# A change to a kernel

A Trainium2 kernel in Tile for eight cores. Each change is traced through the code before it is run; then its result is given, and at the end why.

## The inputs

From the reference program:

~~~python
D_MODEL = 1024
BATCH = 1
SEQ = 1024
DEPTH = 2
GRID_W = 64
CTX_LEN = 256
Q_BLOCK = 128
ROPE_THETA = 10000.0
EPS = 1e-6
N_EVEN = (DEPTH + 1) // 2
N_ODD = DEPTH // 2
A_HEADS = 8
A_Q_LORA = 256
A_KV_LORA = 128
A_NOPE = 64
A_ROPE = 32
A_QK = A_NOPE + A_ROPE
A_V = 64
A_WIDTH = A_HEADS * A_V
B_HEADS = 4
B_D = 64
B_V = 2 * B_D
B_WIDTH = B_HEADS * B_V
E_SIZES = (A_Q_LORA, A_KV_LORA, A_ROPE, A_WIDTH,
           2 * B_HEADS * B_D, 2 * B_HEADS * B_D, B_WIDTH, B_WIDTH)
E_IN = sum(E_SIZES)
E_MIX = A_WIDTH + B_WIDTH
C_HEADS = 8
C_KV_HEADS = 2
C_HD = 128
C_WIDTH = C_HEADS * C_HD
O_SIZES = (C_WIDTH, C_KV_HEADS * C_HD, C_KV_HEADS * C_HD, C_WIDTH)
O_IN = sum(O_SIZES)
kernel_name = 'hybrid_mla_diff_gqa_prefix_trunk'
_drawn_inputs = setup_float32
def setup_float32(seed: int = 0) -> dict:
    key = jax.random.key(0)
    ks = iter(jax.random.split(key, 40))
    def nrm(shape, scale):
        return jax.random.normal(next(ks), shape, jnp.float32) * scale
    def gain(shape):
        return 1.0 + nrm(shape, 0.05)
    D = D_MODEL
    NE, NO = N_EVEN, N_ODD
    inputs = {}
    inputs['x'] = nrm((BATCH, SEQ, D), 1.0)
    inputs['c'] = nrm((BATCH, D), 1.0)
    inputs['ctx'] = nrm((BATCH, CTX_LEN, D), 1.0)
    inputs['c_ctx'] = nrm((D,), 1.0)
    inputs['e_norm_g'] = gain((NE, D))
    inputs['e_w_mod'] = nrm((NE, D, 3 * D), 0.5 * D ** -0.5)
    inputs['e_b_mod'] = nrm((NE, 3 * D), 0.02)
    inputs['e_w_in'] = nrm((NE, D, E_IN), D ** -0.5)
    inputs['a_g_cq'] = gain((NE, A_Q_LORA))
    inputs['a_w_uq'] = nrm((NE, A_Q_LORA, A_HEADS * A_QK), A_Q_LORA ** -0.5)
    inputs['a_g_ckv'] = gain((NE, A_KV_LORA))
    inputs['a_w_ukv'] = nrm((NE, A_KV_LORA, A_HEADS * (A_NOPE + A_V)), A_KV_LORA ** -0.5)
    inputs['a_g_qn'] = gain((NE, A_QK))
    inputs['a_g_kn'] = gain((NE, A_QK))
    inputs['b_g_qn'] = gain((NE, B_D))
    inputs['b_g_kn'] = gain((NE, B_D))
    inputs['b_lam_q1'] = nrm((NE, B_D), 0.1)
    inputs['b_lam_k1'] = nrm((NE, B_D), 0.1)
    inputs['b_lam_q2'] = nrm((NE, B_D), 0.1)
    inputs['b_lam_k2'] = nrm((NE, B_D), 0.1)
    inputs['b_g_out'] = gain((NE, B_V))
    inputs['e_w_out'] = nrm((NE, E_MIX, D), E_MIX ** -0.5)
    inputs['o_norm_g'] = gain((NO, D))
    inputs['o_w_mod'] = nrm((NO, D, 3 * D), 0.5 * D ** -0.5)
    inputs['o_b_mod'] = nrm((NO, 3 * D), 0.02)
    inputs['o_w_in'] = nrm((NO, D, O_IN), D ** -0.5)
    inputs['c_g_qn'] = gain((NO, C_HD))
    inputs['c_g_kn'] = gain((NO, C_HD))
    inputs['o_w_out'] = nrm((NO, C_WIDTH, D), C_WIDTH ** -0.5)
    return inputs
def setup_float32(seed=0):
    import zlib
    import numpy as np
    out = dict(_drawn_inputs(seed))
    spreads = {}
    factors = {'ctx': 4.675,
     'e_norm_g': 8.0,
     'e_b_mod': 4.424,
     'a_g_cq': 8.0,
     'a_w_uq': 5.027,
     'a_g_ckv': 8.0,
     'a_g_qn': 8.0,
     'a_g_kn': 8.0,
     'b_g_qn': 8.0,
     'b_g_kn': 8.0,
     'b_lam_q1': 8.0,
     'b_lam_q2': 8.0,
     'b_lam_k2': 8.0,
     'b_g_out': 8.0,
     'o_norm_g': 8.0,
     'o_b_mod': 8.0,
     'c_g_qn': 8.0,
     'c_g_kn': 8.0}
    for name, (base, spread) in spreads.items():
        noise = np.random.default_rng([zlib.crc32(name.encode()), seed]).standard_normal(out[name].shape)
        drawn = base * np.exp(spread * noise) if base else spread * noise
        out[name] = __import__('jax').numpy.asarray(drawn.astype(out[name].dtype))
    for name, factor in factors.items():
        out[name] = (out[name] * factor).astype(out[name].dtype)
    return out
def setup_inputs():
    return {k: jnp.asarray(v).astype(jnp.bfloat16) for k, v in setup_float32(0).items()}
~~~

## The kernel

This version passes the check below. Parts that the changes do not touch are left out, as marked.

~~~python
import math
from contextlib import ExitStack
import numpy as np
from concourse import bass, masks, mybir
from concourse.libnrt import PhysicalAddress, get_dma_mask_from_physical, logical_to_physical_core_id
F = mybir.dt.float32
FR = mybir.dt.float32r
H = mybir.dt.float16
BF = mybir.dt.bfloat16
ACT = mybir.ActivationFunctionType
OP = mybir.AluOpType
AX = mybir.AxisListType
RG = [list(range(8))]
EPS = 1e-6
GRID_W = 64
LAM_INIT = 0.8 - 0.6 * math.exp(-0.3 * 0)
def input_shard_spec():
    ax = ("core_a", "core_b", "hbm")
    return {
        "x": (None, ax, None),
        "ctx": (None, ax, None),
        "e_w_mod": (None, None, ax),
        "o_w_mod": (None, None, ax),
        "e_b_mod": (None, ax),
        "o_b_mod": (None, ax),
    }
def _angles(dim):
    n = dim // 4
    inv = 10000.0 ** (-np.arange(n, dtype=np.float64) / n)
    t = np.arange(1024)
    return np.concatenate([(t // GRID_W)[:, None] * inv, (t % GRID_W)[:, None] * inv], -1)
def _slot_tables(dim):
    half = dim // 2
    a = np.zeros((128, 10, half))
    a[:, 2:, :] = _angles(dim).reshape(8, 128, half).transpose(1, 0, 2)
    return np.stack([np.cos(a), np.sin(a)], 1).astype(np.float32).reshape(128, -1)
def kernel(tc, ins, outs):
# ... lines 38 to 47 left out
    with tc.sbuf_pool(name="main", bufs=1) as sp, tc.sbuf_pool(name="arena", bufs=1) as ar, tc.sbuf_pool(name="rot", bufs=2) as rot, ExitStack() as stack:
        TAGS = {
# ... lines 50 to 55 left out
        OFFS = {
# ... lines 57 to 63 left out
        def T(shape, dt, name, pool=sp, tag=None):
            key = tag or name
            if key in OFFS:
                return ar.tile(shape, dt, name=name, tag=name, offset=OFFS[key])
            return pool.tile(shape, dt, name=name, tag=TAGS.get(key, key))
        PSP = {}
# ... lines 70 to 72 left out
        def S_tile():
            return PSP["S"].tile([128, 1024], F, name="S", tag="S")
        def T_tile(dt=F):
            return PSP["T"].tile([128, 512 if dt is F else 1024], dt, name="T", tag="T")
        def after(later, earlier):
            tc.add_manual_dep(
                later.ins,
                earlier.ins.name,
                mybir.DependencyInfo(mybir.DependencyClass.Sync, mybir.DependencyReason.DATA),
                reason="keep the DMA queues free for the exchange",
            )
# ... lines 84 to 87 left out
        def vec_rows(dst, row, key, n, eng=sy):
            src = ins[key]
            src = src[0, :] if len(src.shape) == 2 else src[:]
            eng.dma_start(out=dst[row : row + n, :], in_=src.rearrange("(k p) -> k p", p=128))
# ... lines 92 to 111 left out
        SM = {}
# ... lines 113 to 130 left out
            def put(gate_, *pairs):
                for o_, i_ in pairs:
                    after(sy.dma_start(out=o_, in_=i_), gate_)
# ... lines 134 to 148 left out
        def gate_loads(gate):
            after(sy.dma_start(out=wgate[:, :, 0:512], in_=winsrc[:, :, 416:928]), gate)
            after(sy.dma_start(out=wgate[:, :, 512:1024], in_=winsrc[:, :, 2464:2976]), gate)
# ... lines 152 to 168 left out
        def rsqrt_mean(dst, ss, n):
            p = ss.shape[0]
            a.activation(dst, ss, ACT.Ln, bias=epst[0:p, :], scale=1.0 / n)
            a.activation(dst, dst, ACT.Exp, scale=-0.5)
        def silu_parts(dst, src, tmp):
            a.activation(tmp, src, ACT.Exp, scale=-1.0)
            v.tensor_scalar(tmp, tmp, 1e18, 1.0, OP.min, OP.add)
            a.activation(tmp, tmp, ACT.Ln)
            a.activation(tmp, tmp, ACT.Exp, scale=-1.0)
            v.tensor_tensor(dst, src, tmp, OP.mult)
# ... lines 179 to 217 left out
        def scale_shift(l):
            gn = gT[:, 8 * l : 8 * l + 8].unsqueeze(2).broadcast_to([128, 8, 2])
            v.scalar_tensor_tensor(am[l][:], mall[l][:, 8:16, :], 1.0, gn, OP.add, OP.mult)
            return am[l]
# ... lines 222 to 225 left out
        REG = ((0, 0, 128), (1, 128, 160))
        def keep_busy(n, w):
            busy = T_tile()
            for _ in range(n):
                te.matmul(busy[:, 0:384], w[:, 0:128], w[:, 0:384], start=True, stop=True)
# ... lines 231 to 248 left out
        KG = ((0, 3), (3, 3), (6, 2))
        def turned(dst, src, dhl, p, k):
            for i, dg_ in enumerate(dhl):
                te.matmul(dst, src[:, k * 128 : (k + 1) * 128], dg_[0:p, 0:p], start=(i == 0), stop=(i == 1))
# ... lines 253 to 263 left out
        def shifted(src, k0, n, w, t0, t1):
            ks = slice(k0, k0 + n)
            d = hf[:, ks, t0:t1]
            v.tensor_tensor(d, src, am0[:, ks, w : w + 1].broadcast_to([128, n, t1 - t0]), OP.mult)
            v.tensor_tensor(d, d, mall[0][:, ks, w : w + 1].broadcast_to([128, n, t1 - t0]), OP.add)
            a.copy(hhi[:, ks, t0:t1], d)
        def low_part(eng, ks, t0, t1):
            eng.tensor_tensor(hlo[:, ks, t0:t1], hf[:, ks, t0:t1], hhi[:, ks, t0:t1], OP.subtract)
# ... lines 272 to 278 left out
        def SV(key, lo=0, hi=None):
            o, n = SM[key]
            return sm[:, o + lo : o + (n if hi is None else hi)]
        def proj(ps, w, precise, lat=True, tp=None):
            parts = (hhi, hlo) if precise else (hhi,)
            for i, hp in enumerate(parts):
                for k in range(8):
                    lhs = hp[:, k, 0:128] if lat else hp[:, k, 128:160]
                    te.matmul(
                        ps, lhs, w(k), start=(k == 0 and i == 0), stop=(k == 7 and i == len(parts) - 1),
                        tile_position=tp,
                    )
        def W(c0, c1):
            return lambda k: win[:, k, c0:c1]
        XB = T([128, 8, 128], F, "XB")
        XA = T([128, 8, 192], F, "XA")
        XV = T([128, 8, 194], H, "XV")
# ... lines 296 to 301 left out
        RA = T([128, 10, 192], F, "RA")
        RV = T([128, 10, 194], H, "RV")
# ... lines 304 to 334 left out
        def rope_tables(name, cs, nslot, half, keys, lo, eng=v):
            n = len(keys)
            C = T([128, nslot, n, 2 * half], F, "C" + name)
# ... lines 338 to 353 left out
        CB, SB = rope_tables(
            "B", (csB[:, 0], csB[:, 1]), 10, 32, (("b_g_qn", 64**-0.5), ("b_g_kn", 1.0)), 0
        )
        GN = T([128, 64], F, "GN")
# ... lines 358 to 374 left out
        RB = T([128, 10, 128], F, "RB")
        gate_loads(to_heads(XB, xb, RB))
        CA, SA = rope_tables(
# ... lines 378 to 418 left out
        def sum_squares(R, d, name):
            src = R[:].rearrange("p s (w d) -> p (s w) d", d=d)
            sq = T([128, 20, d], F, "sq" + name, tag="sqh")
            sq_ = a.activation(sq[:], src, ACT.Square)
            ss = T([128, 20], F, "ss" + name)
            return sq, ss, sq_
        def sum_reduce(sq, ss):
            return v.reduce_sum(out=ss[:], in_=sq, axis=AX.X)
        def inv_rms(ss, d, name):
            rs = T([128, 20], F, "rs" + name)
            rsqrt_mean(rs[:], ss[:], d)
            return rs[:].rearrange("p (s w) -> p s w", w=2)
        def rope(eng, src, C, Sn, half, tmp, dst):
            eng.tensor_tensor(tmp[:, :, 0:half], src[:, :, half : 2 * half], Sn[:, :, 0:half], OP.mult)
            eng.tensor_tensor(tmp[:, :, half:], src[:, :, 0:half], Sn[:, :, half:], OP.mult)
            eng.tensor_tensor(src, src, C, OP.mult)
            eng.tensor_tensor(dst, src, tmp, OP.add)
# ... lines 436 to 460 left out
        def take(gen, n=10**6):
            for _ in range(n):
                if next(gen, StopIteration) is StopIteration:
                    return
        GL = T([128, 1024], H, "GL")
        GC = T([32, 1024], H, "GC")
# ... lines 467 to 510 left out
        def gates_done():
            for G_, t, p in ((GL, gt, 128), (GC, gtc, 32)):
                if p == 32:
                    v.tensor_scalar(t[:], t[:], 1e18, 1.0, OP.min, OP.add)
                    yield
                    for j in range(2):
                        js = slice(j * 512, (j + 1) * 512)
                        a.activation(t[:, js], t[:, js], ACT.Ln)
                        a.activation(t[:, js], t[:, js], ACT.Exp, scale=-1.0)
                        yield
                g.tensor_tensor(G_[:], G_[:], t[:], OP.mult)
                gv = G_[:, 512:1024].rearrange("p (h d) -> p h d", h=4)
                g.tensor_tensor(gv, gv, gout[0:p].unsqueeze(1).broadcast_to([p, 4, 128]), OP.mult)
                yield
        gt_ = gates()
        take(gt_, 1)
        for i in range(2):
            a.copy(xv_[:, i:8:2, 65:193], c0c[96:128, :].rearrange("p (s d) -> p s d", s=4))
            a.copy(XV[:, i:8:2, 65:193], clv[:].rearrange("p (s d) -> p s d", s=4))
        take(gt_, 1)
        QB = T([128, 10, 128], F, "QB", tag="Qc")
        KB = T([128, 10, 128], F, "KB", tag="Kc")
# ... lines 533 to 588 left out
        for _ in transposed(QB, qTB, idf, F):
            pass
        take(gt_, 1)
        for _ in transposed(KB, kTB, idf, F):
            pass
        OB = T([128, 10, 128], H, "OB")
        OA = T([128, 10, 64], H, "OA")
        nb = [0]
        BATCHES = ((range(0, 2), 2), (range(2, 6), 10), (range(6, 10), 10))
        def row_max(qT, kT, d, b):
# ... lines 599 to 602 left out
            def qk(o, s_, c0, n):
                te.matmul(o, qT[0:d, s_ * 128 : (s_ + 1) * 128], kT[0:d, c0 : c0 + n], start=True, stop=True)
            if nk == 10:
                for i, s_ in enumerate(slots):
                    S = S_tile()
# ... lines 608 to 611 left out
            S = S_tile()
            for i, s_ in enumerate(slots):
                qk(S[:, i * 256 : (i + 1) * 256], s_, 0, 256)
            v.reduce_max(
                out=nmp[:, 1, 0:ns], in_=S[:, 0 : ns * 256].rearrange("p (s k) -> p s k", s=ns), axis=AX.X, negate=True
            )
            if nk == 10:
                v.tensor_tensor(nmx[:, 0:ns], nmp[:, 0, 0:ns], nmp[:, 1, 0:ns], OP.min)
            else:
                v.tensor_copy(nmx[:, 0:ns], nmp[:, 1, 0:ns])
            yield
            mr = T_tile()
            for i in range(ns):
                te.matmul(
                    mr[d : d + 1, i * 128 : (i + 1) * 128], nmx[:, i : i + 1], idb[:], start=True, stop=True,
                    tile_position=(0, d),
                )
            n = ns * 128
            a.copy(qT[d : d + 1, slots[0] * 128 : slots[0] * 128 + n], mr[d : d + 1, 0:n])
            yield
        def values(PT, slots, nk, v0, width, dst):
            per = 2 if width == 128 else 4
            for i0 in range(0, len(slots), per):
                m = min(per, len(slots) - i0)
                O = T_tile()
                Ov = O[:, 0 : m * (width + 1)].rearrange("p (s d) -> p s d", s=m)
                for i in range(m):
                    for k in range(nk):
                        te.matmul(
                            Ov[:, i, :], PT[k][:, (i0 + i) * 128 : (i0 + i + 1) * 128], RV[:, k, v0 : v0 + width + 1],
                            start=(k == 0), stop=(k == nk - 1),
                        )
                        yield
                rz = T([128, 4], F, "rz4", rot)
                v.reciprocal(rz[:, 0:m], Ov[:, :, width])
                for i in range(m):
                    a.activation(dst[:, slots[0] + i0 + i, :], Ov[:, i, 0:width], ACT.Copy, scale=rz[:, i : i + 1])
                yield
        def weave(main, side, ratio):
            acc = 0.0
            for _ in main:
                acc += ratio
                take(side, int(acc))
                acc -= int(acc)
        def chain(*gens):
            for x_ in gens:
                for _ in x_:
                    yield
        nPT = [0]
        def soft_values(passes, v0, width, dst):
            pv = iter(())
            for slots, nk in BATCHES:
                if nPT[0] % 3 == 2:
                    parts = [T([128, 5, 512], H, f"PT2{c}", tag=tag) for c, tag in (("l", "RB"), ("h", "CB"))]
                    PT = [parts[k // 5][:, k % 5, :] for k in range(10)]
                else:
                    whole = T([128, 10, 512], H, f"PT{nPT[0] % 3}")
                    PT = [whole[:, k, :] for k in range(10)]
                nPT[0] += 1
                q0, n = slots[0] * 128, len(slots) * 128
                for k in range(nk):
                    st = T_tile()
                    for i, (qT, kT) in enumerate(passes):
                        te.matmul(
                            st[:, 0:n], kT[:, k * 128 : (k + 1) * 128], qT[:, q0 : q0 + n],
                            start=(i == 0), stop=(i == len(passes) - 1),
                        )
                    a.activation(PT[k][:, 0:n], st[:, 0:n], ACT.Exp)
                    if k:
                        take(pv, 5)
                    yield
                take(pv)
                pv = values(PT, slots, nk, v0, width, dst)
            while next(pv, StopIteration) is not StopIteration:
                take(pv, 5)
                yield
        ROB = T([128, 8, 128], H, "ROB")
        ROA = T([128, 8, 64], H, "ROA")
        rob = T([32, 8, 128], H, "rob")
        roa = T([32, 8, 64], H, "roa")
        def to_tokens(src, lat, cx):
            with tc.collective(replica_groups=RG, shared_outs=[lat[:], cx[:]], sems=1) as cc:
                i1 = cc.remote_dma_broadcast_einops(
                    lat[:], src[:, 2:10, :], remote_sem=cc.sems[0], rearrange="R p S f -> S p R f"
                )
                i2 = cc.remote_dma_broadcast_einops(
                    cx[:],
                    src[:, 0:2, :],
                    remote_sem=cc.sems[0],
                    rearrange="R (S p) t f -> S (t p) R f", sizes={"t": 2},
                )
                cc.wait_inc(cc.sems[0], i1 + i2, acquire=[lat[:], cx[:]])
        wmod[1] = T([128, 8, 384], BF, "wmod1")
        w1src = ins["o_w_in"][0].rearrange("(k p) c -> p k c", p=128)
        wout = T([128, 8, 1024], BF, "wout")
        win1 = T([128, 8, 1952], BF, "win1", tag="win")
        win1g = T([128, 8, 1024], BF, "win1g")
        def load(gate, *pairs):
            for o_, i_ in pairs:
                after(sy.dma_start(out=o_, in_=i_), gate)
        def win1_load(gate, c0, c1):
            load(gate, (win1[:, :, c0:c1], w1src[:, :, c0:c1]))
        qTA = T([128, 1280], FR, "qTA")
        kTA = T([128, 1280], FR, "kTA")
        def prologue_a():
            sqA, ssA, _ = sum_squares(RA, 96, "A")
            yield
            g.tensor_tensor(sqA[:, :, 0:48], sqA[:, :, 0:48], sqA[:, :, 48:96], OP.add)
            yield
            sum_reduce(sqA[:, :, 0:48], ssA)
            rsA = inv_rms(ssA, 96, "A")
            yield
            QA = T([128, 10, 128], F, "QA", tag="Qc")
            KA = T([128, 10, 128], F, "KA", tag="Kc")
            tmpA = T([128, 10, 2, 32], F, "tmpA", tag="sqh")
            q, k = RA[:, :, 0:96], RA[:, :, 96:192]
            g.tensor_tensor(KA[:, :, 0:96], k, rsA[:, :, 1:2].broadcast_to([128, 10, 96]), OP.mult)
            g.memset(KA[:, :, 96:97], 1.0)
            v.tensor_tensor(QA[:, :, 0:96], q, rsA[:, :, 0:1].broadcast_to([128, 10, 96]), OP.mult)
            yield
            rope(g, KA[:, :, 64:96], CA[:, :, 1, :], SA[:, :, 1, :], 16, tmpA[:, :, 1, :], KA[:, :, 64:96])
            g.tensor_copy(KA[:, :, 97:128], KA[:, :, 65:96])
            rope(v, QA[:, :, 64:96], CA[:, :, 0, :], SA[:, :, 0, :], 16, tmpA[:, :, 0, :], QA[:, :, 64:96])
            yield
            a.copy(rnd[:, :, 64:96], QA[:, :, 64:96])
            v.tensor_tensor(QA[:, :, 96:128], QA[:, :, 64:96], rndf[:, :, 64:96], OP.subtract)
            yield
            yield from transposed(KA, kTA, idf, F)
            yield from transposed(QA, qTA, idf, F, gnt)
        def maxes(rows):
            last = None
            for r, n in zip(rows, (1, 5, 5)):
                for i in range(n):
                    take(r, 1)
                    if i == 0 and last:
                        take(last)
                    yield
                last = r
            take(last)
            yield
        def max_b(b):
            return row_max(qTB, kTB, 64, b)
        def max_a(b):
            return row_max(qTA, kTA, 96, b)
        soft_b = soft_values([(qTB, kTB)], 65, 128, OB)
        soft_a = soft_values([(qTA, kTA)], 0, 64, OA)
        win1_load(rv_sent, 1024, 1536)
        win1_load(rv_sent, 0, 512)
        win1_load(rv_sent, 512, 1024)
        yT = T([128, 8, 160], H, "yT")
        TOK = ((128, ROB, ROA, GL, 0), (32, rob, roa, GC, 128))
        ys = [T([128, 1024], H, f"y{t[4]}") for t in TOK]
        wo = []
        def turn_y(y, p, t0, k0, eng=v.tensor_copy):
            tp = T_tile(H)
            for k in range(4):
                te.transpose(tp[:, k * p : (k + 1) * p], y[0:p, (k0 + k) * 128 : (k0 + k + 1) * 128], idh[0:p, 0:p])
            eng(yT[:, k0 : k0 + 4, t0 : t0 + p], tp[:, 0 : 4 * p].rearrange("q (k t) -> q k t", k=4))
        def wo_pass(d, ks):
            o = wo[d // 3][:, d % 3 * 160 :][:, 0:160]
            for k in ks:
                te.matmul(
                    o, wout[:, k, d * 128 : (d + 1) * 128], yT[:, k, :], start=(k == 4 and d % 3 == 0), stop=(k in (3, 7)),
                    skip_group_check=True,
                )
            return o
        def combine_b():
            parts = []
            for (p, rb_, ra_, G_, t0), y in zip(TOK, ys):
                ob = T([128, 4, 128], F, f"ob{t0}")
                o2 = rb_[:].rearrange("p (h i) d -> p h i d", i=2)
                v.scalar_tensor_tensor(ob[0:p], o2[:, :, 1, :], nlam[0:p, :], o2[:, :, 0, :], OP.mult, OP.add)
                sq = T([128, 4, 128], F, f"obq{t0}")
                v.tensor_tensor(sq[0:p], ob[0:p], ob[0:p], OP.mult)
                ss = T([128, 4], F, f"obs{t0}")
                v.reduce_sum(out=ss[0:p], in_=sq[0:p], axis=AX.X)
                parts.append((ob, ss))
                yield
                yield
            for _ in range(2):
                yield
            for (p, rb_, ra_, G_, t0), y, (ob, ss) in zip(TOK, ys, parts):
                rs = T([128, 4], F, f"obr{t0}")
                rsqrt_mean(rs[0:p], ss[0:p], 128)
                v.tensor_tensor(ob[0:p], ob[0:p], rs[0:p].unsqueeze(2).broadcast_to([p, 4, 128]), OP.mult)
                v.tensor_tensor(
                    y[0:p, 512:1024].rearrange("p (h d) -> p h d", h=4), ob[0:p],
                    G_[:, 512:1024].rearrange("p (h d) -> p h d", h=4), OP.mult,
                )
                yield
            for _ in range(4):
                yield
            for t, y in zip(TOK, ys):
                turn_y(y, t[0], t[4], 4)
                yield
        pa = prologue_a()
        mb = maxes([max_b(b) for b in range(3)])
        gd = gates_done()
        take(pa, 1)
        for a_, b_ in (
            (mb, 2), (pa, 1), (gt_, 1), (mb, 1), (gt_, 1), (pa, 1), (mb, 1), (gt_, 1), (pa, 1), (mb, 1), (gt_, 1),
            (mb, 1), (pa, 1), (gt_, 1), (mb, 1),
        ):
            take(a_, b_)
        assert next(gt_, None) is None
        load(rv_sent, (wmod[1][:], ins["o_w_mod"][0].rearrange("(k p) c -> p k c", p=128)))
        load(
            rv_sent,
            (win1g[:, :, 0:512], w1src[:, :, 1536:2048]),
            (win1g[:, :, 512:1024], w1src[:, :, 2048:2560]),
        )
        for i in range(10):
            take(soft_b, 1)
            take(pa, 1)
            if i % 2 == 0:
                take(mb, 1)
        assert next(mb, None) is None and next(pa, None) is None
        take(gd, 1)
        load(rv_sent, (wout[:], ins["e_w_out"][0].rearrange("(k p) c -> p k c", p=128)))
        CC, SC = rope_tables(
            "C", (csC[:, 0:1], csC[:, 1:2]), 1, 64, (("c_g_qn", 128**-0.5), ("c_g_kn", 1.0)), 0, g
        )
        ma = maxes([max_a(b) for b in range(3)])
        for i in range(6):
            take(ma, 1)
            take(soft_b, 2)
            take(gd, 1)
            if i == 2:
                modulation(1)
        for i in range(8):
            if i % 2 == 0:
                take(ma, 1)
            take(soft_b, 1)
            if i % 2 == 1:
                take(soft_a, 1)
        take(soft_b)
        take(gd)
        to_tokens(OB, ROB, rob)
        gbc = T([128, 1024], F, "gbc")
        dg = T([128, 8, 128], FR, "dg")
        for k in range(8):
            g.tensor_scalar(dg[:, k, :], idf[:], mall[1][:, 16 + k, 0:1], None, OP.mult)
        cb = combine_b()
        take(ma, 1)
        for i in range(4):
            take(soft_a, 2)
            if i > 1:
                take(cb, 1)
            take(ma, 1)
        assert next(ma, None) is None
        weave(soft_a, cb, 1.0)
        take(cb)
        to_tokens(OA, ROA, roa)
        am1 = scale_shift(1)
        wo.extend((S_tile(), S_tile(), T_tile()))
        for d in range(8):
            wo_pass(d, range(4, 8))
        for (p, rb_, ra_, G_, t0), y in zip(TOK, ys):
            got = v.tensor_tensor(
                y[0:p, 0:512].rearrange("p (h d) -> p h d", h=8), ra_[:],
                G_[:, 0:512].rearrange("p (h d) -> p h d", h=8), OP.mult,
            )
        for (p, rb_, ra_, G_, t0), y in zip(TOK, ys):
            turn_y(y, p, t0, 0, v.tensor_copy if t0 == 0 else a.copy)
        wout1 = T([128, 8, 1024], BF, "wout1")
        load(got, (wout1[:], ins["o_w_out"][0].rearrange("(k p) c -> p k c", p=128)))
        x1T = T([128, 8, 160], F, "x1T")
        sq1 = T([128, 8, 160], FR, "sqT")
        for k0, n in KG:
            for d in range(k0, k0 + n):
                wo_pass(d, range(0, 4))
            o = wo[k0 // 3][:, 0 : n * 160].rearrange("p (k t) -> p k t", k=n)
            ks = slice(k0, k0 + n)
            for w, t0, t1 in REG:
                v.tensor_tensor(
                    x1T[:, ks, t0:t1], o[:, :, t0:t1],
                    mall[0][:, 16 + k0 : 16 + k0 + n, w : w + 1].broadcast_to([128, n, t1 - t0]), OP.mult,
                )
            (v if k0 == 6 else g).tensor_tensor(x1T[:, ks, :], x1T[:, ks, :], xT[:, ks, :], OP.add)
        sps = T_tile()
        for k0, n in (KG[0], KG[2], KG[1]):
            a.activation(sq1[:, k0 : k0 + n, :], x1T[:, k0 : k0 + n, :], ACT.Square)
            for k in range(k0, k0 + n):
                te.matmul(sps[:, 0:160], ones[:], sq1[:, k, :], start=(k == 0), stop=(k == 5))
        rs1 = T([128, 160], F, "rsT")
        rsqrt_mean(rs1[:], sps[:, 0:160], 1024)
        xn1 = T([128, 8, 160], F, "xn")
        h1 = T([128, 8, 160], H, "h1")
        keep_busy(6, win1[:, 0, :])
        kvp = T_tile()
        kvq = T_tile()
        VL = T([128, 2, 129], H, "VL")
        VC = T([32, 2, 129], H, "VC")
        g.memset(VL[:, :, 128:129], 1.0)
        g.memset(VC[:, :, 128:129], 1.0)
        x1p = T([128, 2, 8, 128], BF, "x1p")
        g.tensor_copy(x1p[:, 0], x1T[:, :, 0:128])
        xnc = xn1[:, :, 128:160]
        g.tensor_tensor(xnc, x1T[:, :, 128:160], rs1[:, 128:160].unsqueeze(1).broadcast_to([128, 8, 32]), OP.mult)
        g.tensor_tensor(xnc, xnc, am1[:, :, 1:2].broadcast_to([128, 8, 32]), OP.mult)
        g.tensor_tensor(h1[:, :, 128:160], xnc, mall[1][:, 0:8, 1:2].broadcast_to([128, 8, 32]), OP.add)
        for k in range(8):
            if k % 2 == 0:
                v.tensor_tensor(
                    xn1[:, k : k + 2, 0:128], x1T[:, k : k + 2, 0:128],
                    rs1[:, 0:128].unsqueeze(1).broadcast_to([128, 2, 128]), OP.mult,
                )
                a.activation(
                    h1[:, k, 0:128], xn1[:, k, 0:128], ACT.Identity, scale=am1[:, k, 0:1], bias=mall[1][:, k, 0:1]
                )
            else:
                v.tensor_scalar(
                    h1[:, k, 0:128], xn1[:, k, 0:128], am1[:, k, 0:1], mall[1][:, k, 0:1], OP.mult, OP.add
                )
            te.matmul(kvp[:], h1[:, k, 0:128], win1[:, k, 1024:1536], start=(k == 0), stop=(k == 7))
        for k in range(8):
            for j in range(4):
                te.matmul(
                    kvq[32 * j : 32 * j + 32, 0:128], h1[:, k, 128:160],
                    win1[:, k, 1024 + 128 * j : 1152 + 128 * j], start=(k == 0), stop=(k == 7),
                    tile_position=(0, 32 * j),
                )
        kst = T([128, 4], F, "kst")
        ksq = T([128, 256], F, "ksq")
        a.activation(ksq[:, 0:128], kvp[:, 0:128], ACT.Square, accum_out=kst[:, 0:1])
        a.activation(ksq[:, 128:256], kvp[:, 128:256], ACT.Square, accum_out=kst[:, 1:2])
        krs = T([128, 4], F, "krs")
        rsqrt_mean(krs[:, 0:2], kst[:, 0:2], 128)
        kcs = T([64, 1], F, "kcs")
        kcq = T([64, 128], F, "kcq")
        a.activation(kcq[:], kvq[0:64, 0:128], ACT.Square, accum_out=kcs[:])
        rsqrt_mean(kcs[:], kcs[:], 128)
        kn = T([128, 2, 128], F, "kn")
        kt_ = T([128, 2, 128], F, "kt_")
        kf = T([128, 2, 128], H, "kf")
        kc = T([64, 128], H, "kc")
        CK, SK = (t[:, 0, 1, :] for t in (CC, SC))
        def rope_raw(x_, main, tmp, n, Ct, St):
            v.tensor_tensor(main, x_, Ct.unsqueeze(1).broadcast_to([128, n, 128]), OP.mult)
            yield
            for i in range(2):
                lo, hi = 64 * i, 64 * (1 - i)
                v.tensor_tensor(
                    tmp[:, :, lo : lo + 64], x_[:, :, hi : hi + 64],
                    St[:, lo : lo + 64].unsqueeze(1).broadcast_to([128, n, 64]), OP.mult,
                )
        for _ in rope_raw(kvp[:, 0:256].rearrange("p (h d) -> p h d", h=2), kn[:], kt_[:], 2, CK, SK):
            pass
        a.copy(VL[:, :, 0:128], kvp[:, 256:512].rearrange("p (h d) -> p h d", h=2))
        a.copy(VC[:, 0, 0:128], kvq[64:96, 0:128])
        a.copy(VC[:, 1, 0:128], kvq[96:128, 0:128])
        g.tensor_tensor(x1p[:, 1], x1T[:, :, 0:128], x1p[:, 0], OP.subtract)
        RK = T([128, 8, 2, 160], H, "RK")
        RVL = T([128, 8, 2, 129], H, "RVL")
        RVC = T([128, 2, 2, 129], H, "RVC")
        v.tensor_tensor(kn[:], kn[:], kt_[:], OP.add)
        v.tensor_tensor(kf[:], kn[:], krs[:, 0:2].unsqueeze(2).broadcast_to([128, 2, 128]), OP.mult)
        v.scalar_tensor_tensor(kc[:], kvq[0:64, 0:128], kcs[:], SV("c_g_kn")[0:64], OP.mult, OP.mult)
        kTl = T([128, 2, 160], H, "kTl")
        qg = {}
        def q_proj(j):
            qg[j] = T_tile()
            for k in range(8):
                if j and k == 1:
                    yield
                te.matmul(
                    qg[j][:], h1[:, k, 0:128], win1[:, k, j * 512 : (j + 1) * 512], start=(k == 0), stop=(k == 7)
                )
        q1 = T([128, 8, 128], F, "q1")
        q1s = T([128, 8, 128], F, "q1s")
        q1f = T([128, 8, 128], H, "q1f")
        qst = T([128, 8], F, "qst")
        qT1 = T([128, 8, 128], H, "qT1")
        def q_norm(j):
            hs = slice(4 * j, 4 * j + 4)
            qv = qg[j][:].rearrange("p (h d) -> p h d", h=4)
            a.activation(q1s[:, hs], qv, ACT.Square)
            yield
            rr = rope_raw(qv, q1[:, hs], q1s[:, hs], 4, CC[:, 0, 0, :], SC[:, 0, 0, :])
            take(rr, 1)
            v.reduce_sum(out=qst[:, hs], in_=q1s[:, hs], axis=AX.X)
            rsqrt_mean(qst[:, hs], qst[:, hs], 128)
            take(rr)
            yield
            (g if j else v).tensor_tensor(q1[:, hs], q1[:, hs], q1s[:, hs], OP.add)
            yield
            v.tensor_tensor(q1f[:, hs], q1[:, hs], qst[:, hs].unsqueeze(2).broadcast_to([128, 4, 128]), OP.mult)
        def q_turn(j, qtp):
            for h in range(4):
                te.transpose(qtp[:, h * 128 : (h + 1) * 128], q1f[:, 4 * j + h, :], idh[:])
            yield
            a.copy(qT1[:, 4 * j : 4 * j + 4].rearrange("p h t -> p (h t)"), qtp[:, 0:512])
        G1 = T([128, 1024], H, "G1")
        gt1 = T([128, 1024], F, "gt1")
        def g_proj(j):
            js = slice(j * 512, (j + 1) * 512)
            gg = y_tile() if j else T_tile()
            for k in range(8):
                if k == 6 and not j:
                    yield
                te.matmul(gg[:], h1[:, k, 0:128], win1g[:, k, js], start=(k == 0), stop=(k == 7))
            yield
            a.activation(gt1[:, js], gg[:], ACT.Exp, scale=-1.0)
            a.copy(G1[:, js], gg[:])
            yield
            v.tensor_scalar(gt1[:, js], gt1[:, js], 1e18, 1.0, OP.min, OP.add)
            yield
            a.activation(gt1[:, js], gt1[:, js], ACT.Ln)
            a.activation(gt1[:, js], gt1[:, js], ACT.Exp, scale=-1.0)
            g.tensor_tensor(G1[:, js], G1[:, js], gt1[:, js], OP.mult)
        qn = [q_norm(0), q_norm(1)]
        gp = [g_proj(0), g_proj(1)]
        qp = q_proj(1)
        take(q_proj(0))
        take(qn[0], 1)
# ... lines 1027 to 1061 left out
        SA_ = stack.enter_context(tc.psum_pool(name="S3", bufs=2, reuse_waits="tile"))
        XA_ = stack.enter_context(tc.psum_pool(name="Xp", bufs=1, reuse_waits="tile"))
        YA_ = stack.enter_context(tc.psum_pool(name="Yp", bufs=1, reuse_waits="tile"))
        wout1s = T([128, 8, 1024], H, "wout1s")
        def fold_gate(k):
            g.tensor_tensor(wout1s[:, k, :], wout1[:, k, :], gbc[:], OP.mult)
        y1 = T([128, 1024], H, "y1")
        y1T = T([128, 8, 128], H, "y1T")
        P, PT = {}, {}
        def a_scores(h):
            kv = h // 4
            S = SA_.tile([128, 1536], F, name="S3", tag="S3")
# ... lines 1074 to 1092 left out
        def y_tile():
            return YA_.tile([128, 512], F, name="Y", tag="Y")
        def x_tile():
            return XA_.tile([128, 1024], H, name="X", tag="X")
        def a_turn(h, X, Yh):
            PT[h] = T([128, 10, 128], H, f"Pt_{h % 2}")
            for i, bank in enumerate((X, Yh)):
                for k in range(5):
                    te.transpose(bank[:, k * 128 : (k + 1) * 128], P[h][:, (5 * i + k) * 128 : (5 * i + k + 1) * 128], idh[:])
        def a_turned(h, X, Yh):
            a.copy(PT[h][:, 0:5, :], X.rearrange("p (k t) -> p k t", k=5))
            v.tensor_copy(PT[h][:, 5:10, :], Yh.rearrange("p (k t) -> p k t", k=5))
        def a_values(h, O):
            kv = h // 4
            for k in range(10):
                te.matmul(
                    O, PT[h][:, k, :], RVL[:, k, kv, :] if k < 8 else RVC[:, k - 8, kv, :],
                    start=(k == 0), stop=(k == 9),
                )
        def a_out(h, O):
            rz = T([128, 1], F, "rz1", rot)
            v.reciprocal(rz[:], O[:, 128:129])
            hs = slice(h * 128, (h + 1) * 128)
            v.scalar_tensor_tensor(y1[:, hs], O[:, 0:128], rz[:], G1[:, hs], OP.mult, OP.mult)
# ... lines 1117 to 1123 left out
        for h in range(7):
            if h + 2 < 8:
                take(sc[h + 2], 1)
            Y = y_tile()
            O = Y[:, 320:449]
# ... lines 1129 to 1143 left out
            if h == 5:
                late = SA_.tile([128, 1536], F, name="S3", tag="S3")
                def y_turn(h0, n, eng):
                    tp = late[:, 1024:1536].bitcast(H)
                    for i in range(n):
                        te.transpose(tp[:, i * 128 : (i + 1) * 128], y1[:, (h0 + i) * 128 : (h0 + i + 1) * 128], idh[:])
                    eng(y1T[:, h0 : h0 + n, :].rearrange("p k t -> p (k t)"), tp[:, 0 : n * 128])
# ... lines 1151 to 1155 left out
        fo = [SA_.tile([128, 1536], F, name="S3", tag="S3")]
        def f_start(j):
            for k in range(4):
                for i in range(2):
                    te.matmul(
                        fo[j][:, k * 128 : (k + 1) * 128], x1p[:, i, 4 * j + k, :], idb[:], start=(i == 0 and k == 0),
                        stop=False, skip_group_check=True,
                    )
        f_start(0)
        Y = y_tile()
# ... lines 1166 to 1171 left out
        def f_proj(j, ks):
            for k in ks:
                te.matmul(
                    fo[j][:, 0:512], y1T[:, k, :], wout1s[:, k, j * 512 : (j + 1) * 512],
                    start=False, stop=(k == 7), skip_group_check=True,
                )
# ... lines 1178 to 1188 left out
        with tc.collective(replica_groups=RG, shared_outs=[allr[:]], sems=2) as cc:
            for arm in tc.SwitchCoreId([mybir.EngineType.Pool], n=512):
                rank = arm.logical % 8
                root = logical_to_physical_core_id(arm.logical - rank, arm.node_id_4, trn_type="TRN2")
                to = PhysicalAddress.from_phys(root, node_id=arm.node_id_4)
                reach = get_dma_mask_from_physical(arm.pa.phys, root)
                if rank:
                    for js, sem in zip(halves, cc.sems):
# ... lines 1197 to 1214 left out
~~~

## The check

Each version is built for the chip and then run in the instruction-level simulator with its race detector on. The run must end, and the outputs must be finite and agree with the reference within bounds. A version can fail by a data race, a semaphore race, a deadlock, NaN or inf, wrong values, a read of memory that it has not written, or a refusal by the build. The simulator fills memory that was never written with NaN and refuses most reads of bytes that still belong to an earlier tile. Tile gives a tile its slot at its first write; tiles of one tag take their slots in the order in which the code first writes them, while other ready work may be reordered; a deadlock over slots is found when the kernel is built.

## Change 1, to the kernel above

~~~diff
--- before.py
+++ after.py
@@ -809,8 +809,8 @@
         gd = gates_done()
         take(pa, 1)
         for a_, b_ in (
-            (mb, 2), (pa, 1), (gt_, 1), (mb, 1), (gt_, 1), (pa, 1), (mb, 1), (gt_, 1), (pa, 1), (mb, 1), (gt_, 1),
-            (mb, 1), (pa, 1), (gt_, 1), (mb, 1),
+            (mb, 3), (pa, 1), (gt_, 1), (mb, 1), (pa, 1), (gt_, 1), (mb, 1), (pa, 1), (gt_, 1), (mb, 1), (gt_, 1),
+            (mb, 1), (pa, 1), (gt_, 1),
         ):
             take(a_, b_)
         assert next(gt_, None) is None
~~~

### Trace

1. The diff has one hunk, the tuple of `(generator, count)` pairs that `take(a_, b_)` walks. It alters the order in which the steps of `mb`, `pa` and `gt_` are emitted. No shape, index, operand, pool, tag or semaphore is written differently. Buffers reached include PSUM tags S and T, `qTB`, `kTB`, `RA`, tags `sqh`, `Qc`, `Kc`, and whatever `gates` owns.

2. Do the totals still agree with the asserts? Old `mb`: 2+1+1+1+1+1 = 7; new: 3+1+1+1+1 = 7. Old `pa`: 4; new: 4, on top of the earlier `take(pa, 1)`. Old `gt_`: 5; new: 5. Every generator therefore leaves the loop in its former state, and `assert next(gt_, None) is None` and the later assert on `mb` and `pa` meet the same state.

3. Positions by hand, as (mb, pa) steps emitted before each of the five `gt_` steps, not counting the earlier `pa` step. Old: (2,1), (3,1), (4,2), (5,3), (6,4), with one `mb` afterwards. New: (3,1), (4,2), (5,3), (6,3), (7,4). So `mb` runs one step earlier throughout, and `pa` one step earlier before the second and third `gt_` steps. Order inside each generator is unchanged.

4. What are the `mb` steps? `maxes` gives batch 0 one step, then five for batch 1. Step 1 writes batch 0's S tile and reduces it. Step 2 begins batch 1, then `take(last)` finishes batch 0 with `mr = T_tile()` and the copy into row 64 of `qTB`. Steps 3 to 6 continue batch 1; step 7 begins batch 2 and finishes batch 1, again with an `mr`. Part of `row_max` is left out, including the body of the slot loop. Its printed inputs are `qT`, `kT` and `idb`; both `transposed(QB, qTB, ...)` and `transposed(KB, kTB, ...)` are exhausted before the list. The first trip thus reads written bytes.

5. Could the moved `mr` of step 7 close a slot cycle? It now stands between the fourth and fifth `gt_` steps instead of after the fifth. Its T tile is written by up to four matmuls and read by `a.copy(qT[d : d + 1, ...], mr[...])` within the same step, so it stays open across no yield. Trouble would need `gates` to hold every T slot across that yield. The body of `gates` and the pool line are left out. The printed code does show that T has several slots: `values` holds an `O = T_tile()` across yields while `soft_values` writes fresh `st = T_tile()` tiles. `kvp` and `kvq` are open together too. One short-lived tile beside a partial gate accumulation needs no more than that pattern.

6. S tiles: does the altered interleaving put more of them between gate steps? Between consecutive `gt_` steps there is exactly one `mb` step in both lists. Each step 3 to 7 begins one S tile. Only the lead changes, three steps instead of two, and each printed S tile in `row_max` is reduced before its yield.

7. `pa` steps in the list: step 2 is the `g.tensor_tensor` on `sqA`, step 3 `sum_reduce` and `inv_rms`, step 4 writes `QA` and `KA`, step 5 `rope`. Does step 4 take `Qc`/`Kc` too early? QB and KB were last read by the exhausted `transposed` loops, so their releases depend only on earlier instructions. For `sqh`, `sqA` is last read by `sum_reduce` in step 3, and `tmpA` is first written in step 5, still later. CA and SA come from `rope_tables("A"...)`, emitted before.

8. Could a `gt_` step feed `mb` or `pa`, or the reverse? In the list `pa` reads RA, CA, SA, epst and tiles of its own; `mb` reads qTB, kTB, idb and tiles of its own. `gates` fills GL, GC, gt and gtc, consumed by `gates_done`, first taken after the list. `win1g` and `wmod1` loads also follow the whole list, so gate reads keep their place before them.

9. PSUM correctness: matmuls of different generators land in different tiles. The PSUM page of the Trainium skill says that a `first_mm` clears bits over the whole bank for the quadrants written. Hence a gate accumulation left open would be harmed only by another group in its own bank. `mr` and S are separate live tiles, so their `start=True` cannot touch it. Reads and writes across engines are on tracked tiles, which gives them their waits.

10. Weighing: a pure re-emission with equal counts, no moved producer behind its consumer, and no tag order altered among printed tiles. The riskiest new access is the T tile of batch 1's `mr` before the last gate step; its closing line is the `a.copy` from `mr` in the same step. The forecast is a pass, with a small remainder for the unseen body of `gates`.

Verdict before the run: it passes the check (chance of passing: 94 in 100).

### Result

The version passed the check.

## Why change 1 passed

A near version deadlocked:

~~~text
concourse.bass_interp.DeadlockException: Deadlock detected!
Tile tmpA_860 (needed by I-872, InstTensorTensor from kernel.py::432) is waiting for a slot of tag 'tmpA' (without tag= or offset=, a tile's tag is its name) of pool 'arena' (bufs=1); live tiles on the bytes of that tag's free slots: win1g_698.
Tile wout_696 (needed by I-971, InstDMACopy from kernel.py::711) is waiting for a slot of tag 'wout' (without tag= or offset=, a tile's tag is its name) of pool 'arena' (bufs=1); live tiles on the bytes of that tag's free slots: gt_567.
If tiles on the same bytes must be live at the same time, give one of them other bytes, for example with offset= or a larger ring window.
[cut]
~~~

From that version to this one:

~~~diff
--- before.py
+++ after.py
@@ -810,6 +810,6 @@
         take(pa, 1)
         for a_, b_ in (
-            (mb, 2), (pa, 1), (gt_, 1), (mb, 1), (gt_, 1), (mb, 1), (gt_, 1), (mb, 1), (gt_, 1), (mb, 1), (gt_, 1),
-            (mb, 1),
+            (mb, 3), (pa, 1), (gt_, 1), (mb, 1), (pa, 1), (gt_, 1), (mb, 1), (pa, 1), (gt_, 1), (mb, 1), (gt_, 1),
+            (mb, 1), (pa, 1), (gt_, 1),
         ):
             take(a_, b_)
@@ -821,8 +821,8 @@
             (win1g[:, :, 512:1024], w1src[:, :, 2048:2560]),
         )
-        for i in range(11):
+        for i in range(10):
             take(soft_b, 1)
             take(pa, 1)
-            if i % 2:
+            if i % 2 == 0:
                 take(mb, 1)
         assert next(mb, None) is None and next(pa, None) is None
~~~

The place most easily broken is the byte range that `tmpA` shares with `win1g`. The message shows it: `tmpA_860` waits for a slot while `win1g_698` lives on those bytes. The `OFFS` entries are left out, so the overlap is known from the message only.

`tmpA` is first written by `rope(g, KA[:, :, 64:96], ...)` in `prologue_a`'s fifth step. In the near version one `pa` step stood before the list and one in it, so only steps 1 and 2 preceded `load(rv_sent, (win1g[:, :, 0:512], ...), ...)`. The `rope` came afterwards. `win1g` is last read by `g_proj`, whose `h1` depends on `KA` through `kTA`, `soft_a`, `OA`, `y` and `x1T`; so `tmpA` waited for a release that waited for `tmpA`.

The message's second line, `wout_696` held by `gt_567`, is likely a consequence: the read of `gt` by `g.tensor_tensor(G_[:], G_[:], t[:], OP.mult)` follows the blocked Pool `rope`.

In this version the list holds four `(pa, 1)` entries, so 1 + 4 = 5 steps precede the load. The last, in `(mb, 1), (pa, 1), (gt_, 1),`, writes and reads `tmpA` first, and `win1g` then waits for its release. The rule, tiles sharing bytes cannot be live together, comes from the message.

On a chip. No chip run of this version is shown, and a pass in the simulator leaves that open.

The trace in hindsight. The forecast was right. Step 2 carries it: four `pa` entries plus the earlier one, so the loads meet the same state. Step 7 places `tmpA`'s first write in step 5 and step 8 notes that the `win1g` load follows the list, but the two are never joined: the shared bytes are missed, and step 10 names the `mr` tile as riskiest instead. Steps 4 and 6 rested partly on the unseen slot loop of `row_max`; steps 5 and 8 on unseen `gates`, whose T-slot doubt the pass settles for the build and simulator.

To carry over. When generator steps are re-emitted around a prefetch load, count the steps before the load and check that every tile sharing its bytes is first written before it, if the prefetched tile's last reader depends on that tile.
